# A change to a kernel

A Trainium2 kernel in raw Bass. Each change is traced through the code before it is run; then its result is given, and at the end why.

## The inputs

From the reference program:

~~~python
D_MODEL = 1024
BATCH = 1
SEQ = 256
DEPTH = 2
D_MIX = D_MODEL
D_CONV = D_MIX // 4
D_POOL = D_MIX // 4
D_ATTN = D_MIX // 2
N_HEADS = 4
HEAD_DIM = D_ATTN // (2 * N_HEADS)
V_DIM = 2 * HEAD_DIM
CONV_WIDTH = 31
POOL_WINDOWS = (2, 4, 8, 16)
N_POOL_GROUPS = len(POOL_WINDOWS)
POOL_GROUP_DIM = D_POOL // N_POOL_GROUPS
D_FF = 256 * ((8 * D_MODEL // 3 + 255) // 256)
D_IN = 2 * D_CONV + D_POOL + 3 * D_ATTN
Q_BLOCK = 128
NORM_EPS = 1e-6
GRID_W = 64
CTX_LEN = 256
N_EVEN = (DEPTH + 1) // 2
N_ODD = DEPTH // 2
EPS = 1e-6
FOURIER_GROUPS = 4
FOURIER_GROUP_DIM = 128
FOURIER_WIDTH = FOURIER_GROUPS * FOURIER_GROUP_DIM
CONV_GROUPS = 4
CONV_WIDTH_2 = 512
CONV_K = 3
EVEN_IN = FOURIER_WIDTH + 3 * CONV_WIDTH_2
EVEN_OUT = FOURIER_WIDTH + CONV_WIDTH_2
N_HEADS_2 = 16
N_KV_HEADS = 4
GQA_GROUP = N_HEADS_2 // N_KV_HEADS
HEAD_DIM_2 = 64
Q_DIM = N_HEADS_2 * HEAD_DIM_2
KV_DIM = N_KV_HEADS * HEAD_DIM_2
QKV_OUT = Q_DIM + 2 * KV_DIM
WINDOW = 128
ATT_BLOCK = 128
def setup_inputs(seed=0):
    out = dict(first_inputs(seed))
    for name, value in second_inputs(seed + 1).items():
        if name != "x":
            out[name + "_2"] = value
    return out
def setup_inputs(seed=0):
    import zlib
    import numpy as np
    out = dict(_drawn_inputs(seed))
    spreads = {}
    factors = {'ffn1_norm': 2.698,
     'conv_dw_bias': 2.738,
     'conv_ln_gain': 4.008,
     'conv_ln_bias': 4.471,
     'q_norm': 3.2,
     'k_norm': 3.308,
     'attn_subln': 3.243,
     'ffn2_norm': 3.976,
     'ctx_2': 2.675,
     'b_mod_2': 2.793,
     'norm_mix_g_2': 4.798,
     'norm_ffn_g_2': 12.941,
     'q_norm_g_2': 45.084,
     'k_norm_g_2': 51.369,
     'sink_logit_2': 8.0,
     'b_router_g_2': 34.945,
     'b_router_e_2': 50.732}
    for name, (base, spread) in spreads.items():
        noise = np.random.default_rng([zlib.crc32(name.encode()), seed]).standard_normal(out[name].shape)
        drawn = base * np.exp(spread * noise) if base else spread * noise
        out[name] = __import__('jax').numpy.asarray(drawn.astype(out[name].dtype))
    for name, factor in factors.items():
        out[name] = (out[name] * factor).astype(out[name].dtype)
    return out
~~~

## The kernel

This version passes the check below. Parts that the changes do not touch are left out, as marked.

~~~python
from contextlib import ExitStack
import concourse.bass as bass
import numpy as np
from concourse import mybir
ALU = mybir.AluOpType
ACT = mybir.ActivationFunctionType
X = mybir.AxisListType.X
F32 = mybir.dt.float32
F32R = mybir.dt.float32r
U32 = mybir.dt.uint32
I32 = mybir.dt.int32
P = 128
D = 1024
KD = D // P
SEQ = 256
DEPTH = 2
RAW = 4
RAW_UP = 6
SPLIT = 3
PC = 256
BANK = 512
# ... lines 22 to 27 stand in the diff
HD = 64
CONV_W = 31
PAD = CONV_W // 2
EXPERTS = 32
# ... lines 32 to 36 left out
EXTRA = (8, 4)
BLOCKS = tuple(EXPERTS + e for e in EXTRA)
BLOCK_BASE = (0, BLOCKS[0])
HEADS2 = 16
# ... lines 41 to 47 stand in the diff
               ("odd", 6), ("odd_out", 4), ("moe1", 6 * EXPERTS), ("extra1", 6 * EXTRA[1])]
    for name, n in stages:
        base[name] = g
        g += n
    return base
def const_table():
    cols, at = [], {}
    def put(name, a):
        a = np.asarray(a, np.float32).reshape(P, -1)
        at[name] = (sum(c.shape[1] for c in cols), a.shape[1])
        cols.append(a)
# ... lines 59 to 72 left out
    at["resident"] = (0, sum(c.shape[1] for c in cols))
# ... lines 74 to 85 left out
    return np.ascontiguousarray(np.concatenate(cols, 1)), at
def build(nc, A, out):
    G0 = panel_plan()
    _, CA = const_table()
    lam_init = [0.8 - 0.6 * float(np.exp(-0.3 * l)) for l in range(DEPTH)]
    slopes = [float(np.exp2(np.float32(-8.0 * (h + 1) / HEADS))) for h in range(HEADS)]
    mod_dram = nc.dram_tensor("mod_rows", (2, 2 * 6 * D), F32, kind="Internal").ap()
    h_dram = nc.dram_tensor("router_rows", (4 * P, D), F32, kind="Internal").ap()
    y_dram = nc.dram_tensor("expert_rows", (BLOCKS[0] * P, D), F32, kind="Internal").ap()
    R0, R1, R2, R3 = 0, 4096, 4096 + 3072, 4096 + 3072 + 3456
    with ExitStack() as ctx:
        def sb(name, shape, dt=F32):
            return ctx.enter_context(nc.sbuf_tensor(name, shape, dt))
        def sem(name):
            return ctx.enter_context(nc.semaphore(name))
        raw = sb("raw", [P, RAW, KD * PC])
        w_hi = sb("w_hi", [P, SPLIT, KD * PC], F32R)
        w_lo = sb("w_lo", [P, SPLIT, KD * PC], F32R)
        t_hi = sb("t_hi", [P, T_COLS], F32R)
        t_lo = sb("t_lo", [P, T_COLS], F32R)
        xres = sb("x_rows", [P, 4, D])
        W = sb("work", [P, R3 + 6144])
# ... lines 108 to 114 left out
        cond = sb("cond", [P, KD, 2])
# ... lines 116 to 127 left out
        ps = ctx.enter_context(nc.psum_tensor("ps", [P, 8, BANK], F32))
# ... lines 129 to 132 left out
        def w(a, n):
            return W[:, a:a + n]
        ident, tri, iota = k("ident"), k("tri"), k("iota")
        hrow = w(R0, 4096).rearrange("p (t d) -> p t d", t=4)
        def gain(n):
            return w(R3 + 1024 if n < 7 else R1 + 1024 if n == 7 else R1 + 2048, D)
# ... lines 139 to 158 left out
        at1 = w(R0 + 3584, 512).rearrange("p (b n) -> p b n", b=2)
        osq = w(R2 + 1024, 512)
        on = w(R2 + 1536, 512)
# ... lines 162 to 168 stand in the diff
        a_rows = w(R0, 2048).rearrange("p (t n) -> p t n", t=4)
        pt = w(R0 + 2048, 1024).rearrange("p (b n) -> p b n", b=2)
        dft_l = w(R0 + 3072, 1024).rearrange("p (t n) -> p t n", t=2)
# ... lines 172 to 193 left out
        def r(at, *shape):
            v = w(R2 + at, int(np.prod(shape)))
# ... lines 196 to 223 left out
        r_ini = r(2056, 2, 4).bitcast(I32)
        r_blkf = r(2064, 2, 4)
        r_inf = r(2072, 2, 4)
# ... lines 227 to 232 stand in the diff
        panel_done = sem("panel_done")
        x_landed = sem("x_landed")
        const_landed = sem("const_landed")
        cond_landed = sem("cond_landed")
        bmod_landed = sem("bmod_landed")
        ones_ready = sem("ones_ready")
        cond_ready = sem("cond_ready")
        mod_copied = sem("mod_copied")
        mod_stored = sem("mod_stored")
# ... lines 242 to 315 left out
        xg_landed = [[sem(f"gathered_{m}_{i}") for i in range(2)] for m in range(DEPTH)]
# ... lines 317 to 336 left out
        for l in range(DEPTH):
            gain_src += [A["ffn1_norm"][l], A["mix_norm"][l], A["ffn2_norm"][l], A["post_norm"][l]]
        for l in range(DEPTH):
            gain_src += [A["norm_mix_g_2"][l], A["norm_ffn_g_2"][l]]
        MODB = [16 * c for c in (5, 10, 15, 18)]
        GATE = [16 * c for c in (2, 4, 5, 6)]
        def expert_layer(p):
            for m, end in ((0, G0["odd"]), (1, 1 << 30)):
                if G0[f"moe{m}"] <= p < end:
                    return m
        def slot(p):
            m = expert_layer(p)
            if m is not None:
                p0 = G0[f"moe{m}"]
                x = (p - p0) % (SPLIT + 1)
                if x == SPLIT:
                    return T(AT + 512, KD * PC)
                p = p0 + x
            return w_hi[:, p % SPLIT, :], w_lo[:, p % SPLIT, :]
        def raw_slot(p):
            m = expert_layer(p)
            if m is None:
                skipped = (6 * EXPERTS + 6 * EXTRA[0]) // RAW if p >= G0["odd"] else 0
                return raw[:, p % RAW, :], landed[p % RAW], 16 * (p // RAW + 1 - skipped)
            y = p - G0[f"moe{m}"]
            x = y % RAW_UP
            at = raw[:, (p - y + x) % RAW, :] if x < RAW else w(R3 + (x - RAW) * KD * PC, KD * PC)
            return at, expert_landed[x], 16 * (BLOCK_BASE[m] + y // RAW_UP + 1)
        def hi3(pair):
            return [v.rearrange("p (k n) -> p k n", k=KD) for v in pair]
        def hi3_down(pair):
            return [v.rearrange("p (k n) -> p k n", k=2) for v in pair]
        def T(a, n):
            return t_hi[:, a:a + n], t_lo[:, a:a + n]
        CONST_DMAS = 11
        block = ctx.enter_context(nc.Block())
        @block.sync
        def _(sp):
            def load(p, j, src, down=False):
                m = expert_layer(j)
# ... lines 377 to 382 stand in the diff
                    sp.wait_ge(w_ready, p - RAW_UP + 1)
                dst, landed_in, _ = raw_slot(j)
                sp.dma_start(dst.rearrange("p (k n) -> p k n", k=2 if down else KD), src).then_inc(landed_in, 16)
            def cols(wt, c0):
                return wt.rearrange("(k p) n -> p k n", p=P)[:, :, bass.ds(c0, PC)]
# ... lines 388 to 401 stand in the diff
                    load(p0 + 3 * u - 1, p0 + j, cols(wg, u * PC))
                    load(p0 + 3 * u, p0 + j + 1, cols(wu, u * PC))
                    load(p0 + 3 * u + 1, p0 + j + 2, rows(wd, u * 2 - 2), True)
                load(p0, p0, cols(wg, 0))
                load(p0 + 1, p0 + 1, cols(wu, 0))
                with sp.Fori(0, 2) as i:
# ... lines 408 to 412 left out
            def panels(name, wt, starts):
                for j, c0 in enumerate(starts):
                    p = G0[name] + j
                    load(p, p, cols(wt, c0))
            for l in range(DEPTH):
                ffn(2 * l, A["ffn1_w_gate"][l], A["ffn1_w_up"][l], A["ffn1_w_down"][l])
                panels(f"in{l}", A["w_in"][l], range(0, 9 * PC, PC))
                panels(f"out{l}", A["w_out"][l], range(0, 4 * PC, PC))
                ffn(2 * l + 1, A["ffn2_w_gate"][l], A["ffn2_w_up"][l], A["ffn2_w_down"][l])
            def moe(m):
                p0 = G0[f"moe{m}"]
                w1, w3, w2 = (A[n][m].rearrange("e a b -> (e a) b") for n in ("w1_2", "w3_2", "w2_2"))
                def up(wt, e, half):
                    return wt.rearrange("(k p) n -> p k n", p=P)[:, bass.ds(e * KD, KD), half * PC:(half + 1) * PC]
# ... lines 427 to 438 left out
                with sp.Fori(1, EXPERTS // 2 - 1) as i:
# ... lines 440 to 442 left out
                q0 = G0[f"extra{m}"]
                sp.wait_ge(table_ready, m + 1)
                used = sp.value_load(extra_used[0:1, 0:1], min_val=0, max_val=EXTRA[m])
                with sp.Fori(0, EXTRA[m] // 2) as i:
                    for v in range(2):
                        q = q0 + 12 * i + 6 * v
                        js = [q0 + 6 * v + x for x in range(6)]
                        with sp.If(used > 2 * i + v):
                            e = sp.value_load(extra_id[0:1, bass.ds(2 * i + v, 1)], min_val=0, max_val=EXPERTS - 1)
# ... lines 452 to 457 left out
                        with sp.Else():
                            for x in range(6):
                                _, landed_in, count = raw_slot(js[x])
                                sp.wait_ge(landed_in, count - 16 + 32 * i)
                                sp.sem_inc(landed_in, 16)
            panels("even", A["w_in_even_2"][0], range(0, 8 * PC, PC))
            panels("even_out", A["w_out_even_2"][0], range(0, 4 * PC, PC))
            moe(0)
            panels("odd", A["w_qkv_2"][0], range(0, 6 * PC, PC))
            panels("odd_out", A["w_o_2"][0], range(0, 4 * PC, PC))
            moe(1)
        @block.tensor
        def _(pe):
            def product(dst, a, b, start, stop):
                pe.matmul(dst, a[0], b[0], start=start, stop=False)
                pe.matmul(dst, a[0], b[1], start=False, stop=False)
                return pe.matmul(dst, a[1], b[0], start=False, stop=stop)
            def at(pair, *idx):
                return [v[idx] for v in pair]
            def norm_T(n):
                nt = NORMS[n]
                pe.wait_ge(row_ready, TILE0[n + 1])
                for j in range(2 * nt):
                    for q in range(4):
                        kk, t = (2 * j + q // 2, q % 2) if nt == 2 else (j, q)
                        mm = pe.transpose(ps[:, j, q * P:(q + 1) * P], hrow[:, t, kk * P:(kk + 1) * P], ident)
                    mm.then_inc(tr_ready, 1)
            def rows_product(p, lhs, nt, out_at):
                pe.wait_ge(w_ready, p + 1)
                wt = hi3(slot(p))
                for t in range(nt):
# ... lines 489 to 508 stand in the diff
                p0 = G0[f"ffn{f}"]
                pe.wait_ge(hT_lo, BANK0[n + 1])
                def gate_up(u, j, par):
                    for half in range(2):
                        p = p0 + (3 * u - 1 if j else 0) + half
                        pe.wait_ge(w_ready, p + 1)
                        wt = hi3(slot(p0 + j + half))
                        for c in range(2):
                            for kk in range(KD):
                                mm = product(ps[:, 4 + 2 * par + c, half * PC:(half + 1) * PC],
                                             at(wt, slice(None), kk, slice(c * P, (c + 1) * P)),
                                             T(kk * 256, 256), kk == 0, kk == KD - 1)
                        mm.then_inc(panel_done, 1)
                def ffn_down(u, p, j, par, start=False, stop=False):
                    pe.wait_ge(w_ready, p + 1)
                    pe.wait_ge(act_ready, FF_UNITS * f + u + 1)
                    wt = hi3_down(slot(p0 + j))
                    for c in range(2):
                        for t in range(2):
                            for half in range(2):
                                mm = product(ps[:, 2 * t + half, :], T(AT + (2 * par + c) * 256 + t * P, P),
                                             at(wt, slice(None), c, slice(half * BANK, (half + 1) * BANK)),
                                             start and c == 0, stop and c == 1)
                    mm.then_inc(panel_done, 1)
# ... lines 533 to 535 left out
                with pe.Fori(0, 4) as i:
# ... lines 537 to 542 left out
                ffn_down(10, p0 + 32, 32, 0, stop=True)
            def mix1(l):
                n = 4 * l + 1
                p = G0[f"in{l}"]
                hT = lambda kk, t: T(kk * 256 + t * P, P)
                pe.wait_ge(hT_lo, BANK0[n + 1])
                for b in range(2):
                    pe.wait_ge(w_ready, p + b + 1)
                    for c in range(2):
                        for kk in range(KD):
                            mm = product(ps[:, b, c * 256:(c + 1) * 256],
                                         at(hi3(slot(p + b)), slice(None), kk, slice(c * P, (c + 1) * P)),
                                         T(kk * 256, 256), kk == 0, kk == KD - 1)
                    mm.then_inc(panel_done, 1)
                rows_product(p + 2, hT, 2, lambda t: ps[:, 2, t * 256:(t + 1) * 256])
# ... lines 558 to 642 left out
                for q in range(4):
                    rows_product(G0[f"out{l}"] + q, lambda kk, t: T(2048 + kk * 256 + t * P, P), 2,
                                 lambda t: ps[:, 2 * t + q // 2, (q % 2) * 256:(q % 2) * 256 + 256])
            for l in range(DEPTH):
# ... lines 647 to 652 left out
            hT4 = lambda kk, t: T(kk * 512 + t * P, P)
            hT2t = lambda kk, t: T(kk * 256 + t * P, P)
            def even():
                p = G0["even"]
                norm_T(8)
                pe.wait_ge(hT_lo, BANK0[9])
                for half in range(2):
                    rows_product(p + half, hT4, 4, lambda t: ps[:, t, half * 256:half * 256 + 256])
                def chans(pp, b0):
                    pe.wait_ge(w_ready, pp + 1)
                    for c in range(2):
                        for kk in range(KD):
                            mm = product(ps[:, b0 + c, :], at(hi3(slot(pp)), slice(None), kk, slice(c * P, (c + 1) * P)),
                                         T(kk * 512, 512), kk == 0, kk == KD - 1)
                    mm.then_inc(panel_done, 1)
                chans(p + 2, 4)
                chans(p + 3, 6)
# ... lines 670 to 677 left out
                def along_seq(i):
                    s, grp = divmod(i, 4)
# ... lines 680 to 699 left out
                for q in range(4):
                    rows_product(G0["even_out"] + q, lambda kk, t: T(kk * 512 + t * P, P),
                                 4, lambda t: ps[:, 2 * t + q // 2, (q % 2) * 256:(q % 2) * 256 + 256])
            def moe(m):
                nt, n = TILES[m], 9 + 2 * m
                nb, b0, p0, q0 = BLOCKS[m], BLOCK_BASE[m], G0[f"moe{m}"], G0[f"extra{m}"]
# ... lines 706 to 708 left out
                for t in range(nt):
                    for part in range(2):
                        for kk in range(KD):
                            mm = pe.matmul(ps[:, 0, t * NLOG:(t + 1) * NLOG], lhs(kk, t)[part].bitcast(F32),
                                           router_w[:, m, kk, :], start=kk == 0 and part == 0,
                                           stop=kk == KD - 1 and part == 1)
# ... lines 715 to 726 left out
                def turn(b, par):
                    pe.wait_ge(xg_landed[m][par], 8 * (b - par) + 16)
                    for kk in range(KD):
                        mm = pe.transpose(psf[:, kk * P:(kk + 1) * P], xg[:, par, kk * P:(kk + 1) * P], ident)
                    mm.then_inc(xgt_ready, 1)
                def wide(p, j, par, half, which):
                    pe.wait_ge(w_ready, p + 1)
                    wt = hi3(slot(j))
                    for kk in range(KD):
                        mm = product(ps[:, 2 + half, which * PC:(which + 1) * PC], T(par * 1024 + kk * P, P),
                                     at(wt, slice(None), kk, slice(None)), kk == 0, kk == KD - 1)
                    mm.then_inc(panel_done, 1)
                def turn_act(b, half):
                    pe.wait_ge(mact_ready, 2 * (b0 + b) + half + 1)
                    for c in range(2):
                        mm = pe.transpose(ps[:, 4 + half, c * P:(c + 1) * P], am[:, half, c * P:(c + 1) * P], ident)
                    mm.then_inc(mat_ready, 1)
                def moe_down(p, j, b, half, first=False):
                    pe.wait_ge(w_ready, p + 1)
                    pe.wait_ge(maT_lo, 2 * (b0 + b) + half + 1)
                    if half == 0 and not first:
                        pe.wait_ge(y_act, b0 + b)
                        pe.wait_ge(y_dve, b0 + b)
                    wt = hi3_down(slot(j))
                    for c in range(2):
                        for h in range(2):
                            mm = product(ps[:, 6 + h, :], T(AT + half * 256 + c * P, P),
                                         at(wt, slice(None), c, slice(h * BANK, (h + 1) * BANK)),
                                         half == 0 and c == 0, half == 1 and c == 1)
                    mm.then_inc(panel_done, 1)
                def block_of(b, par, p, j, first=False, last=False):
                    pe.wait_ge(xgT_lo, 2 * (b0 + b) + 2)
                    if first:
# ... lines 760 to 771 left out
                    moe_down(p + 4, j + 4, b, 0, first=first and b0 == 0)
                turn(0, 0)
                block_of(0, 0, p0, p0, first=True)
                block_of(1, 1, p0 + 6, p0 + 6)
                with pe.Fori(1, EXPERTS // 2 - 1) as i:
# ... lines 777 to 783 left out
                with pe.Fori(0, EXTRA[m] // 2) as i:
                    for v in range(2):
# ... lines 786 to 797 left out
                        with pe.Else():
                            pe.drain()
                            pe.sem_inc(panel_done, 6)
                            pe.sem_inc(xgt_ready, 1)
                            pe.sem_inc(mat_ready, 2)
            def odd():
# ... lines 804 to 837 left out
                def values(i):
                    h, qt = divmod(i, 2)
# ... lines 840 to 856 left out
                for q in range(4):
                    rows_product(G0["odd_out"] + q, lambda kk, t: T(kk * 256 + t * P, P), 2,
# ... lines 859 to 861 left out
            odd()
            moe(1)
        @block.scalar
        def _(act):
            def load(dst, src, s):
                act.dma_start(dst, src).then_inc(s, 16)
            def consts(name):
                a, n = CA[name]
                return A["consts"][:, a:a + n]
            def split(p, j=None, i12=0):
                j = p if j is None else j
                m = expert_layer(j)
                src, landed_in, count = raw_slot(j)
                act.wait_ge(landed_in, count + (16 * 12 // (RAW if m is None else RAW_UP)) * i12)
                if m is not None and j >= G0[f"moe{m}"] + SPLIT:
                    act.wait_ge(panel_done, p - SPLIT)
                elif not isinstance(p, int) or p >= SPLIT:
# ... lines 879 to 885 stand in the diff
            load(w(R3 + 2560, 1024), A["rows1"].partition_broadcast(P), const_landed)
            act.wait_ge(ones_ready, 1)
            for half in range(2):
                load(pool_bd[64 * half:64 * half + 64, :, :, 64 * half:64 * half + 64].rearrange("p l c n -> p (l c) n"),
                     A["pool_w"].rearrange("l (c h) i o -> h i (l c) o", h=2)[half], const_landed)
            load(cols1[:, :, :], A["cols1"], const_landed)
            load(router_w[:, :, :, :], A["router_w"], const_landed)
            load(router_b[:, :, :].rearrange("p l n -> p (l n)"), A["router_b"].partition_broadcast(P), const_landed)
# ... lines 894 to 912 stand in the diff
                nt = {8: 4, 9: 4, 10: 4}.get(n, 2)
                act.activation(std[:, 63:64], eps[:, 0:1], ACT.Sqrt)
                if n in (0, 8):
# ... lines 916 to 918 left out
                for t in range(nt // 2, nt):
                    act.activation(hrow[:, t, :], xres[:, t, :], ACT.Square, scale=D ** -0.5, accum_out=ss[:, t:t + 1])
# ... lines 921 to 927 left out
                for j in range(2 * NORMS[n]):
                    act.wait_ge(tr_ready, BANK0[n] + j + 1)
                    act.copy(t_hi[:, j * BANK:(j + 1) * BANK], ps[:, j, :]).then_inc(hT_hi, 1)
                if n < 7:
                    load(gain(n + 1), gain_src[n + 1].partition_broadcast(P), gain_landed)
            def ffn(f):
                p0 = G0[f"ffn{f}"]
                def unit(u, par, i=0, v=0):
                    split(p0 + 3 * u + 2, p0 + 3 * v + 2, i)
                    act.wait_ge(panel_done, p0 + 3 * u + 1 if v else p0 + 2)
# ... lines 938 to 943 left out
                with act.Fori(0, 2) as i:
# ... lines 945 to 950 left out
            def mix1(l):
                p = G0[f"in{l}"]
                split(p + 3)
                act.wait_ge(panel_done, p + 2)
# ... lines 955 to 957 left out
                act.wait_ge(panel_done, p + 3)
                act.copy(w(R2, 512), ps[:, 2, :]).then_inc(up_ready, 1)
                split(p + 5)
                split(p + 6)
                act.wait_ge(panel_done, p + 5)
                act.activation(sqt, psf[:, 3 * BANK:5 * BANK], ACT.Square).then_inc(sq_ready, 1)
# ... lines 964 to 967 left out
                act.wait_ge(panel_done, p + 7)
                act.activation(sqt, psf[:, 5 * BANK:7 * BANK], ACT.Square).then_inc(sq_ready, 1)
                act.wait_ge(dps_ready, l + 1)
                act.copy(w(R2 + 512, 512), ps[:, 2, :]).then_inc(dT_ready, 1)
# ... lines 972 to 975 left out
                act.wait_ge(panel_done, p + 9)
                act.copy(v1[:, 0, :], ps[:, 7, :])
                act.copy(v1[:, 1, :], ps[:, 0, :]).then_inc(v_ready, 1)
# ... lines 979 to 998 left out
                def weights_T(i):
                    act.wait_ge(at_ready, 8 * l + i + 1)
                    act.copy(at1[:, i % 2, :], ps[:, 1, (i % 2) * 256:(i % 2) * 256 + 256]).then_inc(aT_ready, 1)
# ... lines 1002 to 1009 left out
                for i in range(9):
# ... lines 1011 to 1019 left out
                    if i == 8:
# ... lines 1021 to 1027 left out
                        act.copy(t_hi[:, 2048:3072], ystage).then_inc(ys_hi, 1)
# ... lines 1029 to 1053 left out
            def even():
# ... lines 1055 to 1060 left out
                act.wait_ge(panel_done, p + 2)
                for t in range(4):
                    act.copy(a_rows[:, t, :], ps[:, t, :]).then_inc(acopy, 1)
# ... lines 1064 to 1066 left out
                act.wait_ge(panel_done, p + 6)
                for m in range(4):
                    act.copy(cT[:, m, :], ps[:, m, :]).then_inc(ccopy, 1)
# ... lines 1070 to 1072 left out
                def seq_copy(i):
                    act.wait_ge(pt_ready, i + 1)
                    act.copy(pt[:, i % 2, :], ps[:, i % 2, :]).then_inc(ptc_ready, 1)
                def chan_copy(i):
                    s, grp = divmod(i, 4)
                    act.wait_ge(f_ready, i + 1)
                    act.copy(t_hi[:, grp * 512 + s * 256:grp * 512 + s * 256 + 256], ps[:, 2 + i % 2, 0:256]).then_inc(fc_hi, 1)
# ... lines 1080 to 1088 left out
            def moe(m):
# ... lines 1090 to 1101 left out
                def rows_hi(b, par):
                    act.wait_ge(xgt_ready, b0 + b + 1)
                    for h in range(2):
                        act.copy(t_hi[:, par * 1024 + h * BANK:par * 1024 + (h + 1) * BANK], ps[:, h, :]).then_inc(xgT_hi, 1)
                def tanh(b, half, done):
                    act.wait_ge(panel_done, done)
                    act.activation(sgm[:, half, :], ps[:, 2 + half, 0:256], ACT.Tanh, scale=0.5).then_inc(mtanh_ready, 1)
                def act_hi(b, half):
                    act.wait_ge(mat_ready, 2 * (b0 + b) + half + 1)
                    act.copy(t_hi[:, AT + half * 256:AT + half * 256 + 256], ps[:, 4 + half, 0:256]).then_inc(maT_hi, 1)
                def out_rows(b, par, done, first=False):
                    act.wait_ge(panel_done, done)
                    if not first:
                        act.wait_ge(y_stored[par], 8 * (b0 + b - par))
                    act.copy(ysb[:, par, 0:BANK], ps[:, 6, :]).then_inc(y_act, 1)
# ... lines 1117 to 1139 left out
                block_of(1, 1, p0 + 6, p0 + 6, first=m == 0)
                block_of(2, 0, p0 + 12, p0 + 12, first=m == 0)
                block_of(3, 1, p0 + 18, p0 + 18)
                with act.Fori(2, EXPERTS // 2 - 1) as i:
# ... lines 1144 to 1150 left out
                with act.Fori(0, EXTRA[m] // 2) as i:
                    for v in range(2):
# ... lines 1153 to 1166 left out
                        with act.Else():
                            act.drain()
                            act.sem_inc(w_hi_ready, 6)
                            act.sem_inc(xgT_hi, 2)
                            act.sem_inc(mtanh_ready, 2)
                            act.sem_inc(maT_hi, 2)
                            act.sem_inc(y_act, 1)
                            act.wait_ge(y_stored[v], 8 * (b0 + b - v))
                            act.sem_inc(y_stored[v], 16)
                if m == 0:
                    act.wait_ge(w_ready, G0["odd"])
                    norm_rows(10)
                    split(G0["odd"])
                    split(G0["odd"] + 1)
                for t in range(nt):
                    act.wait_ge(yg_landed[t], 32 * (m + 1))
                    y1 = yg[t][:, 0, :]
                    act.activation(y1, y1, ACT.Copy, scale=gates[:, 0, t:t + 1]).then_inc(y1_ready, 1)
            def odd():
                p = G0["odd"]
# ... lines 1187 to 1194 left out
                act.wait_ge(panel_done, p + 4)
                act.activation(sq2, psf[:, 0:4 * BANK], ACT.Square).then_inc(sq_ready, 1)
# ... lines 1197 to 1200 left out
                act.wait_ge(panel_done, p + 6)
                act.activation(sq2[:, 0:1024].rearrange("p (t n) -> p t n", t=4), ps[:, 4:8, 0:256],
                               ACT.Square).then_inc(sq_ready, 1)
                for t in range(4):
                    act.copy(v2[:, t, :], ps[:, 4 + t, 256:512]).then_inc(v2_ready, 1)
# ... lines 1206 to 1208 left out
                for b in range(4):
                    t, j = divmod(b, 2)
                    act.wait_ge(qkt_ready, 4 + b + 1)
                    act.copy(qT2[:, 4 * j:4 * j + 4, t * P:(t + 1) * P],
                             ps[:, b, :].rearrange("p (h n) -> p h n", h=4)).then_inc(qkT_ready, 1)
                for h in range(4):
                    act.wait_ge(qkt_ready, 8 + h + 1)
                    act.copy(kT2[:, h, :], ps[:, 4 + h, :]).then_inc(qkT_ready, 1)
# ... lines 1217 to 1223 left out
                def weights_T(i):
                    act.wait_ge(at_ready, 16 + i + 1)
                    act.copy(pT2[:, i % 2, :], ps[:, 2 + i % 2, :]).then_inc(aT_ready, 1)
# ... lines 1227 to 1233 left out
                for b in range(4):
                    act.copy(t_hi[:, b * BANK:(b + 1) * BANK], ps[:, 4 + b, :]).then_inc(ao_hi, 1)
# ... lines 1236 to 1239 left out
            odd()
# ... lines 1241 to 1246 left out
        def _(dve):
            def spread(v, shape):
                return v.unsqueeze(len(shape) - 1).to_broadcast(shape)
            def rest(dst, src, hi):
                return dve.tensor_tensor(dst, src, hi.bitcast(F32), ALU.subtract)
            def split(p, j=None):
                j = p if j is None else j
                dve.wait_ge(w_hi_ready, p + 1)
                hi, lo = slot(j)
                rest(lo, raw_slot(j)[0], hi).then_inc(w_ready, 1)
# ... lines 1257 to 1272 left out
                dve.drain()
                newton(rs[:, a:b], var[:, a:b], rt[:, a:b])
                dve.drain()
# ... lines 1276 to 1305 stand in the diff
                for t in range(nt // 2):
                    dve.tensor_tensor_reduce(hrow[:, t, :], xres[:, t, :], xres[:, t, :], 1 / D, 0.0,
                                             ALU.mult, ALU.add, ss[:, t:t + 1])
# ... lines 1309 to 1328 left out
            def hT_rest(n, mid=None):
                if mid is not None:
                    split(mid)
                for j in range(2 * NORMS[n]):
                    dve.wait_ge(hT_hi, BANK0[n] + j + 1)
                    a = slice(j * BANK, (j + 1) * BANK)
                    rest(t_lo[:, a], ps[:, j, :], t_hi[:, a]).then_inc(hT_lo, 1)
            def residual(last_panel, scale):
                dve.wait_ge(panel_done, last_panel)
                for t in range(2):
                    dve.scalar_tensor_tensor(xres[:, t, :], psf[:, 2 * t * BANK:(2 * t + 2) * BANK], scale,
                                             xres[:, t, :], ALU.mult, ALU.add)
                dve.drain().then_inc(x_ready, 1)
            def ffn(f):
                p0 = G0[f"ffn{f}"]
                def unit(u, par, v):
# ... lines 1345 to 1349 left out
                    hi, lo = (t.rearrange("p (c n) -> p c n", c=2) for t in T(AT + par * 512, 512))
                    dve.tensor_copy(hi, g)
                    dve.drain()
                    rest(lo, g, hi).then_inc(act_ready, 1)
# ... lines 1354 to 1376 left out
            def mix1(l):
# ... lines 1378 to 1439 left out
                def sub_norm(qt):
# ... lines 1441 to 1455 left out
                    rest(lo, ps[:, 2, :].rearrange("p (h n) -> p h n", h=4), hi).then_inc(ao_lo, 1)
                for i in range(9):
# ... lines 1458 to 1467 left out
                    if i == 8:
                        dve.wait_ge(ys_hi, l + 1)
                        rest(t_lo[:, 2048:3072], ystage, t_hi[:, 2048:3072]).then_inc(ys_lo, 1)
# ... lines 1471 to 1485 left out
            def gated_residual(last_panel, nt, gate_rows):
                dve.wait_ge(gate_landed, gate_rows)
                dve.wait_ge(panel_done, last_panel)
# ... lines 1489 to 1494 left out
            def even():
# ... lines 1496 to 1503 left out
                dve.wait_ge(panel_done, p + 4)
# ... lines 1505 to 1509 left out
                dve.wait_ge(panel_done, p + 8)
                split(p + 10)
                dve.drain()
                for j in range(4):
# ... lines 1514 to 1528 left out
                    rest(lo, conv2_y[:, j % 2, :], hi).then_inc(conv2_ready, 1)
                    for i in (2 * j, 2 * j + 1):
# ... lines 1531 to 1533 left out
                        rest(lo, ps[:, 2 + i % 2, 0:256], hi).then_inc(fc_lo, 1)
# ... lines 1535 to 1549 left out
            def moe(m):
# ... lines 1551 to 1664 left out
                def rows_lo(b, par):
                    for h in range(2):
                        dve.wait_ge(xgT_hi, 2 * (b0 + b) + h + 1)
                        a = slice(par * 1024 + h * BANK, par * 1024 + (h + 1) * BANK)
                        rest(t_lo[:, a], ps[:, h, :], t_hi[:, a]).then_inc(xgT_lo, 1)
# ... lines 1670 to 1673 left out
                def act_lo(b, half):
                    dve.wait_ge(maT_hi, 2 * (b0 + b) + half + 1)
                    a = slice(AT + half * 256, AT + half * 256 + 256)
                    rest(t_lo[:, a], ps[:, 4 + half, 0:256], t_hi[:, a]).then_inc(maT_lo, 1)
                def out_rows(b, par, done, first=False):
                    dve.wait_ge(panel_done, done)
                    if not first:
                        dve.wait_ge(y_stored[par], 8 * (b0 + b - par))
                    dve.tensor_copy(ysb[:, par, BANK:2 * BANK], ps[:, 7, :]).then_inc(y_dve, 1)
# ... lines 1683 to 1711 left out
                with dve.Fori(0, EXTRA[m] // 2) as i:
                    for v in range(2):
# ... lines 1714 to 1727 left out
                        with dve.Else():
                            dve.drain()
                            dve.sem_inc(w_ready, 6)
# ... lines 1731 to 1768 left out
            def odd():
# ... lines 1770 to 1833 left out
                for b in range(4):
                    dve.wait_ge(ao_hi, 4 + b + 1)
                    a = slice(b * BANK, (b + 1) * BANK)
                    rest(t_lo[:, a], ps[:, 4 + b, :], t_hi[:, a]).then_inc(ao_lo, 1)
# ... lines 1838 to 1900 left out
def kernel(**inputs):
# ... lines 1902 to 1904 left out
    I = {n: np.asarray(v) for n, v in inputs.items()}
    def cols(v):
        return v.reshape(v.shape[0], -1, P).transpose(0, 2, 1)
# ... lines 1908 to 1933 left out
~~~

## The check

Each version is built for the chip and then run in the instruction-level simulator with its race detector on. The run must end, and the outputs must be finite and agree with the reference within bounds. A version can fail by a data race, a semaphore race, a deadlock, NaN or inf, wrong values, a read of memory that it has not written, or a refusal by the build. The simulator fills memory that was never written with NaN and refuses most reads of bytes that still belong to an earlier tile. The race detector takes semaphore waits and drains, with what follows from them, as order. Queue order serves between TensorE's matmuls and transposes, except in the row-tile case below; on another engine it does not order a compute instruction's write after an earlier compute instruction's read, whatever the distance. It also counts as data races, when nothing orders them, two engines on one PSUM bank and 32-partition quadrant, reads included; two matmuls from different row tiles of one tiling mode into one bank and quadrant; and two Pool instructions in which different Q7 cores both read or both write the same 16 partitions, the cores being counted from each operand's start partition. A wait on an engine's compute instruction covers its earlier compute instructions. Most reads of SBUF or PSUM bytes last written under another tensor's name are refused, padding included.

## Change 1, to the kernel above

~~~diff
--- before.py
+++ after.py
@@ -22,6 +22,9 @@
 AT = 2048
 T_COLS = AT + 512 + KD * PC
 FF = 2816
+MOD_COLS = 2048
+MOD_GROUPS = 2 * 6 * D // MOD_COLS
+MOD_PANELS = KD * MOD_GROUPS
 FF_UNITS = FF // PC
 EPS = 1e-6
 HEADS = 4
@@ -41,7 +44,7 @@
 BIG = 1e30
 def panel_plan():
     base, g = {}, 0
-    stages = [("mod", 48)]
+    stages = []
     for l in range(DEPTH):
         stages += [(f"ffn{2 * l}", 3 * FF_UNITS), (f"in{l}", 9), (f"out{l}", 4), (f"ffn{2 * l + 1}", 3 * FF_UNITS)]
     stages += [("even", 8), ("even_out", 4), ("moe0", 6 * EXPERTS), ("extra0", 6 * EXTRA[0]),
@@ -162,7 +165,10 @@
         cols1 = sb("cols1", [P, DEPTH, 2 * CONV_W + 8])
         lam = sb("lam", [P, 8])
         m1 = sb("row_stats", [P, 2, 8])
-        modrow = W[0:2, 0:12288]
+        def modrow(q):
+            return W[32 * q:32 * q + 2, 0:MOD_GROUPS * BANK].rearrange("p (g n) -> p g n", g=MOD_GROUPS)
+        def mod_quarter(flat, q):
+            return flat.rearrange("s (g q n) -> q s g n", q=4, n=BANK)[q]
         sc_rows = w(R3, 2048).rearrange("p (s d) -> p s d", s=2)
         sh_rows = w(R3 + 2048, 2048).rearrange("p (s d) -> p s d", s=2)
         g_rows = w(R3 + 4096, 2048).rearrange("p (s d) -> p s d", s=2)
@@ -227,6 +233,8 @@
         r_blk = r(2080, 8, 40)
         r_onehot = r(2400, 8, P)
         landed = [sem(f"raw_landed_{i}") for i in range(RAW)]
+        mod_landed = [sem(f"mod_landed_{i}") for i in range(RAW)]
+        mod_done = sem("mod_panel_done")
         expert_landed = [sem(f"expert_raw_landed_{i}") for i in range(RAW_UP)]
         w_hi_ready = sem("w_hi_ready")
         w_ready = sem("w_ready")
@@ -377,6 +385,8 @@
                 if m is None or j < G0[f"moe{m}"] + RAW:
                     if j >= RAW:
                         sp.wait_ge(w_ready, p - RAW + 1)
+                    else:
+                        sp.wait_ge(mod_done, MOD_PANELS - RAW + j + 1)
                 elif j < G0[f"moe{m}"] + RAW_UP:
                     sp.wait_ge(row_ready, TILE0[10 + 2 * m])
                 else:
@@ -388,14 +398,13 @@
             def rows(wt, k0):
                 return wt.rearrange("(k p) n -> p k n", p=P)[:, bass.ds(k0, 2), :]
             sp.dma_start(xres[:, 0:2, :], A["x"][0].rearrange("(t p) d -> p t d", p=P)).then_inc(x_landed, 16)
-            wmod = [A["w_mod_2"][l] for l in range(DEPTH)]
-            for l in range(DEPTH):
-                if l == 0:
-                    for j in range(12):
-                        load(j, j, cols(wmod[0], PC * j))
-                with sp.Fori(1 - l, 2) as i:
-                    for j in range(12):
-                        load(24 * l + 12 * i + j, 12 + j, cols(wmod[l], 12 * PC * i + PC * j))
+            for i in range(MOD_PANELS):
+                g, kk = divmod(i, KD)
+                l, c0 = divmod(g * MOD_COLS, 6 * D)
+                if i >= RAW:
+                    sp.wait_ge(mod_done, i - RAW + 1)
+                sp.dma_start(raw[:, i % RAW, :], A["w_mod_2"][l][kk * P:(kk + 1) * P, c0:c0 + MOD_COLS]
+                             ).then_inc(mod_landed[i % RAW], 16)
             def ffn(f, wg, wu, wd):
                 p0 = G0[f"ffn{f}"]
                 def unit(u, j):
@@ -489,20 +498,17 @@
                     for kk in range(KD):
                         mm = product(out_at(t), lhs(kk, t), at(wt, slice(None), kk, slice(None)), kk == 0, kk == KD - 1)
                 mm.then_inc(panel_done, 1)
-            def mod_panels(i, first):
-                for j in range(12):
-                    pe.wait_ge(w_ready, 12 * i + j + 1)
-                    if not first or j >= 6:
-                        pe.wait_ge(mod_copied, 12 * i + j - 5)
-                    for kk in range(KD):
-                        mm = product(ps[:, j % 6, 0:PC], T(kk * P, P), at(hi3(slot(j)), slice(None), kk, slice(None)),
-                                     kk == 0, kk == KD - 1)
-                    mm.then_inc(panel_done, 1)
-            pe.wait_ge(cond_ready, 2)
-            mod_panels(0, True)
-            with pe.Fori(1, 4) as i:
-                mod_panels(i, False)
-            pe.wait_ge(mod_copied, 48)
+            pe.wait_ge(cond_ready, 1)
+            for i in range(MOD_PANELS):
+                g, kk = divmod(i, KD)
+                pe.wait_ge(mod_landed[i % RAW], 16 * (i // RAW + 1))
+                if kk == 0 and g >= 2:
+                    pe.wait_ge(mod_copied, g - 1)
+                for q in range(4):
+                    mm = pe.matmul(ps[32 * q:32 * q + 2, g % 2, :], cond[:, kk, :], raw[:, i % RAW, q * BANK:(q + 1) * BANK],
+                                   start=kk == 0, stop=kk == KD - 1)
+                mm.then_inc(mod_done, 1)
+            pe.wait_ge(mod_copied, MOD_GROUPS)
             pe.wait_ge(const_landed, 16 * CONST_DMAS)
             pe.wait_ge(ones_ready, 1)
             def ffn(f, n):
@@ -879,7 +885,9 @@
                     act.wait_ge(panel_done, p - SPLIT + 1)
                 act.copy(slot(j)[0], src).then_inc(w_hi_ready, 1)
             load(cond[:, :, :], A["cond_cols"], cond_landed)
-            load(modrow, A["b_mod_2"].rearrange("l v -> (l v)").partition_broadcast(2), bmod_landed)
+            for q in range(4):
+                flat = A["b_mod_2"].rearrange("l v -> (l v)").partition_broadcast(2)
+                load(modrow(q), mod_quarter(flat, q), bmod_landed)
             load(K[:, :], consts("resident"), const_landed)
             load(w(R3 + 2048, 512), consts("ndist"), const_landed)
             load(xres[:, 2:4, :].rearrange("p a b -> p (a b)"), consts("band"), const_landed)
@@ -894,19 +902,13 @@
             load(rows2[:, :], A["rows2"].partition_broadcast(P), const_landed)
             load(conv2_w[:, :, :], A["conv2_cols"], const_landed)
             act.wait_ge(cond_landed, 16)
-            act.activation(cond[:, :, :], cond[:, :, :], ACT.Silu)
-            act.drain()
-            act.copy(t_hi[:, 0:1024].rearrange("p (k n) -> p k n", k=KD)[:, :, 0:2], cond[:, :, :]).then_inc(cond_ready, 1)
-            for j in range(12):
-                split(j)
-            with act.Fori(1, 4) as i:
-                for j in range(12):
-                    split(12 * i + j, j, i)
-            split(48)
-            split(49)
-            act.wait_ge(mod_copied, 48)
-            act.dma_start(mod_dram, modrow).then_inc(mod_stored, 16)
-            act.wait_ge(mod_stored, 16)
+            act.activation(cond[:, :, :], cond[:, :, :], ACT.Silu).then_inc(cond_ready, 1)
+            split(0)
+            split(1)
+            act.wait_ge(mod_copied, MOD_GROUPS)
+            for q in range(4):
+                load(mod_quarter(mod_dram, q), modrow(q), mod_stored)
+            act.wait_ge(mod_stored, 64)
             load(gain(0), gain_src[0].partition_broadcast(P), gain_landed)
             act.dma_start(y_dram[EXPERTS * P:, :], A["w_out"][0][0:EXTRA[0] * P, :]).then_inc(extra_filled, 16)
             def norm(n, mid=None):
@@ -1276,30 +1278,17 @@
             dve.memset(eps[:, :], EPS)
             dve.memset(ones_c[:, :], 1 / 256)
             dve.memset(w(R3 + 3584, 512), 0.0)
-            dve.memset(t_hi[:, 0:1024].bitcast(F32), 0.0)
-            dve.memset(t_lo[:, 0:1024].bitcast(F32), 0.0)
             dve.memset(ones[:, :], 1.0).then_inc(ones_ready, 1)
-            def mod_add(p, j):
-                dve.wait_ge(panel_done, p + 1)
-                a = bass.ds(p * PC, PC)
-                dve.tensor_tensor(modrow[:, a], modrow[:, a], ps[0:2, j % 6, 0:PC], ALU.add).then_inc(mod_copied, 1)
-            dve.wait_ge(cond_ready, 1)
-            rest(t_lo[:, 0:1024].rearrange("p (k n) -> p k n", k=KD)[:, :, 0:2], cond[:, :, :],
-                 t_hi[:, 0:1024].rearrange("p (k n) -> p k n", k=KD)[:, :, 0:2]).then_inc(cond_ready, 1)
-            dve.wait_ge(bmod_landed, 16)
-            for j in range(12):
-                split(j)
-                if j >= 2:
-                    mod_add(j - 2, j - 2)
-            with dve.Fori(1, 4) as i:
-                for j in range(12):
-                    split(12 * i + j, j)
-                    mod_add(12 * i + j - 2, (j - 2) % 12)
-            split(48)
-            mod_add(46, 46)
-            split(49)
-            mod_add(47, 47)
-            dve.wait_ge(mod_stored, 16)
+            dve.wait_ge(bmod_landed, 64)
+            for g in range(MOD_GROUPS):
+                dve.wait_ge(mod_done, KD * (g + 1))
+                for q in range(4):
+                    row = modrow(q)[:, g, :]
+                    add = dve.tensor_tensor(row, row, ps[32 * q:32 * q + 2, g % 2, :], ALU.add)
+                add.then_inc(mod_copied, 1)
+            split(0)
+            split(1)
+            dve.wait_ge(mod_stored, 64)
             dve.wait_ge(const_landed, 16 * CONST_DMAS)
             dve.wait_ge(x_landed, 16)
             def norm(n, nt, modulated=False, rows_out=True):
~~~

### Trace

1. The hunks, in order.
   - Constants: `MOD_COLS` 2048, `MOD_GROUPS` 6, `MOD_PANELS` 48.
   - `panel_plan`: the `("mod", 48)` stage goes, so every `G0` falls by 48 and `G0["ffn0"]` becomes 0.
   - `modrow(q)`: W partitions 32q..32q+1, columns 0..3071. `mod_quarter` is a DRAM view.
   - New semaphores: `mod_landed[4]` and `mod_done`.
   - SP `load`: gains an `else` for static `j < RAW`.
   - SP mod loop: 48 row panels of [128, 2048] into `raw`.
   - PE: 4 fp32 matmuls per panel into banks 0 and 1, at partitions 32q.
   - ACT: four bias loads, `cond` used in place, splits 0 and 1, four stores.
   - DVE: 6 groups of 4 adds, splits 0 and 1, waits of 64.

2. Mod indices. Group 0 gives l=0, c0=0; group 2 gives c0=4096; group 3 gives l=1, c0=0; group 5 gives l=1, c0=4096. Panel kk holds rows kk*128 onwards, the contraction slice that `cond[:, kk, :]` carries. Column q*512+n of group g is flat column 2048g+512q+n, which is what `"s (g q n) -> q s g n"` names. The shapes on both sides are [2, 6, 512]. The values agree.

3. Operand legality. Stationary `cond[:, kk, :]` is fp32 [128, 2], moving is fp32 [128, 512], and the output is one 2 KiB bank at start partition 0, 32, 64 or 96. The Trainium skill's TensorE page gives those four starts as the column tiles. Could `start=True` of one quarter clear another? The PSUM page says that `first_mm` clears the bank on the quadrants written, and each quarter has its own quadrant. These are column tiles, not row tiles, so the bank may be shared. Each DVE add has one PSUM input and one SBUF input. This closes.

4. PSUM turnover. At g=2, kk=0, PE waits `mod_copied` >= 1, so group 0 has been read from bank 0. At g=5 it waits >= 4, which means groups 0..3 are copied; bank 1 last held group 3. DVE waits `mod_done` >= 8(g+1): 8 for g=0, 48 for g=5. PE fills the other bank while DVE reads. The final `pe.wait_ge(mod_copied, MOD_GROUPS)` precedes later bank use. Closed.

5. Raw slots inside the mod stage. Panel 4 waits `mod_done` >= 1, panel 47 waits >= 44, and each covers the slot's previous panel. PE waits `mod_landed[i % 4]` >= 16*(i//4+1): 16 for panel 0, 192 for panel 47. Only one DMA per slot semaphore is in flight, because reissue follows PE's consumption. Closed.

6. Bias, sum and store. `bmod_landed` collects four increments of 16, and DVE waits the full 64 before it adds. ACT waits `mod_copied` >= 6, stores four quarters, and both ACT and DVE wait 64. The Silu output is published by `cond_ready` 1, which PE awaits. The removed memsets of `t_hi` and `t_lo` served only the old padded stationary operand in the printed lines. Closed.

7. First FFN loads. `load(p0, p0, ...)` is now panel 0, static j=0: `sp.wait_ge(mod_done, MOD_PANELS - RAW + j + 1)` is 45, and mod panel 44 was the last in slot 0. Panel 1 waits 46 for mod panel 45. Both are right. Both splits wait `landed[0]` and `landed[1]` at 16, which matches the first increment on those semaphores.

8. The next statement is `with sp.Fori(0, 2) as i:`. Its body (lines 408 to 412) is left out, but the printed `unit(u, j)` fixes much of it: `load(p0 + 3 * u - 1, p0 + j, ...)`, then j+1, then j+2. Panel 2 (u=1) follows panels 0 and 1, so trip 0 of the loop begins with panel 2. The second argument must be a Python integer, since `raw_slot(j)` indexes the list `landed[p % RAW]`; it serves both trips. ACT's factor of 12 panels per trip (`16 * 12 // RAW` per `i12`, with `act.Fori(0, 2)`) fits trips at panels 2..13 and 14..25, with natural static indices 2..13 in both.

9. Does one static index choose the right wait in both trips? `if j >= RAW: sp.wait_ge(w_ready, p - RAW + 1)` tests j, not p. Before the change `p0` was 48, so every FFN index exceeded RAW; the old mod code even passed `12 + j` inside its loop. Now `p0` is 0 for f=0.
   - With index 2, trip 0: panel 2 waits `mod_done` >= 47, correct. Trip 1: panel 14 also goes to raw slot 2 but waits only `mod_done` >= 47, long since met. It needs `w_ready` >= 11, so that panel 10 has been split.
   - With an index congruent to 2 mod 4 but at least 4, trip 1 would be right, but trip 0 would wait `w_ready` >= -1, which does not put panel 2 behind mod panel 46: only `mod_done` >= 46 is known.
   So the hidden choice does not remove the fault.

10. Does an earlier SP wait cover panel 14? The preceding panel 13 has static index 13, so SP waits `w_ready` >= 10: panels 0..9 are split. Panel 10 occupies slot 2, and its ACT copy and DVE subtraction are not covered; its load into slot 2 need not even have landed. Panel 15 with index 3 waits `mod_done` >= 48, while slot 3 still belongs to panel 11, which needs `w_ready` >= 12. The DMA write of panel 14 is therefore unordered with ACT's `act.copy(slot(j)[0], src)` and DVE's `rest(lo, raw_slot(j)[0], hi)` of panel 10. Panel 16, with index 4, waits `w_ready` >= 13 again, but that comes after both writes were issued.

11. Side effects. `landed[2]` can also have the DMAs of panels 10 and 14 in flight together, which blurs ACT's wait for panel 10 (48). The DMA page warns of two DMAs in flight sharing one semaphore. It is the same missing wait, met as a semaphore fault. Wrong weights could follow too. Later FFNs have p0 of 46 or more and always take the `w_ready` branch.

12. Weighing. The mod stage itself is ordered and correct. The first FFN's looped loads lose their slot-reuse wait for panels 14 and 15, and the raw buffer is overwritten with no ordering against its readers. The overlap of bytes is the primary fault, ahead of the shared `landed` semaphore and of wrong values. The forecast is a data race on `raw`; the semaphore reading is the nearest alternative.

Verdict before the run: it fails with a data race (chance of passing: 6 in 100).

### Result

The version failed with a data race.

~~~text
RaceCondition: Single-core race (core 0)
WRITE(raw) without proper synchronization with prior op READ(raw) which is Activation instruction #45, but this WRITE is only synchronized with Activation instructions through #44. The current op is SDMA packets on HWDGE queue of SP (qSPDynamicHW) engines 0,1,2,3,4,5,6,7,8,9,10,11,12,13,14,15 (#63 on engine 0).
Prior Instruction I-10965 : ACT TensorCopy wait:S[panel_done]>=R[Activation_tmp_10962] out=[dt.float32r@w_hi_set+2048:[[6144, 128], [1, 2048]]] in=[dt.float32@raw_set+4096:[[8192, 128], [1, 2048]]]  update:S[w_hi_ready]++1
Current Instruction I-163 :  SP DMACopy out=[dt.float32@raw_set+4096:[[8192, 128], [256, 8], [1, 256]], R64[SP_bcreg0_lo:SP_bcreg0_hi]] in=[dt.float32@in_ffn1_w_gate_set:R[SP_tmp_161][[2816, 128], [360448, 8], [1, 256]], R64[SP_bcreg0_lo:SP_bcreg0_hi]] queue=qSPDynamicHW mode=Copy oob_is_err=True cce_op=AluOpType.bypass single_packet=False ant_dge_precooked=True  update:S[raw_landed_2]+=16
~~~

## Trying a fix

Steps 9 and 10 found it: I-163, the looped `ffn1_w_gate` load, writes `raw_set+4096`, slot 2, unordered with ACT's split copy I-10965, Activation #45. Static index 2 drops `w_ready` on trip 1; index 3 does likewise. Looped loads need 0 on trip 0 and at least 11 or 12 afterwards.

~~~diff
--- before.py
+++ after.py
@@ -388,4 +388,6 @@
                     else:
                         sp.wait_ge(mod_done, MOD_PANELS - RAW + j + 1)
+                        if not isinstance(p, int):
+                            sp.wait_ge(w_ready, p - j)
                 elif j < G0[f"moe{m}"] + RAW_UP:
                     sp.wait_ge(row_ready, TILE0[10 + 2 * m])
~~~

With the likely indices 2 and 3, `p - j` is 0 on trip 0 and 12 on trip 1, so panels 0 to 11 are split before panels 14 and 15 are issued. Those splits need no panel beyond 13, so no deadlock is expected, and one DMA per `landed` semaphore is restored there. The risks are a register wait for 0 and a later fault in left-out lines that this one hid; both seem small. Chance of passing: 85 in 100.

The patched version passed the check.

The run confirms that `sp.wait_ge(w_ready, p - j)` puts the looped loads behind the slot's readers; the patched version was not run on a chip. That indices 2 and 3 serve both trips rests in part on left-out lines. The patch cures the fault and keeps the whole change. It is one split stricter than needed in one place: panel 14 waits for 12 splits where 11 would do. The printed lines show no other place to mend.

## Why change 1 failed

The deciding rule is in the code: a slot's next load must wait for its last reader, and that reader depends on the panel p, not on the static index j that `if j >= RAW:` tests. Before the change `G0["ffn0"]` was 48, so every FFN index exceeded `RAW` and took the `w_ready` wait. A run on a chip could also go wrong (not run): the overview page of the Trainium skill calls unsynchronised concurrent access to one memory a real hazard.

The trace in hindsight. Step 9 decided it, with step 10 showing that panel 13's wait stops at panel 9; both hold. Recounted: 14 - 4 + 1 = 11, 48 - 4 + 2 + 1 = 47, 13 - 4 + 1 = 10, 16 × (10 // 4 + 1) = 48, and the second FFN starts at 33 + 9 + 4 = 46.

Steps 8 and 9 leaned on the left-out loop body. The gate source and slot 2 in the message fit index 2, and a larger index for slot 2 would have made panel 14 wait `w_ready` >= 11, which orders panel 10's copy.

Step 11's two transfers in flight on `landed[2]` were not reported. The patched version lacks that fault, since panel 14 now waits `w_ready` >= 12, by which time panel 10 has landed and been split.

To carry over. When a change renumbers panels so that some static indices cross a threshold that a wait tests, recheck every test on a static index inside a hardware loop: one choice of wait, made at build time, serves all trips, so run the second trip with its real panel number.
